# A change to a kernel

A Trainium2 kernel in raw Bass. Each change is traced through the code before it is run; then its result is given, and at the end why.

## The inputs

From the reference program:

~~~python
D_MODEL = 1024
BATCH = 1
SEQ = 512
DEPTH = 1
CHUNK = 64
N_PREV_CHUNKS = 8
BAND_CHUNKS = N_PREV_CHUNKS + 1
N_HEADS = 16
HEAD_DIM = 64
D_ATTN = N_HEADS * HEAD_DIM
D_CONV = D_MODEL
CONV_WIDTH = 3
MAX_REL = 256
D_FF = 4 * D_MODEL
N_BRANCHES = 2
EPS = 1e-6
NEG_INF = -1e30
DEPTH_2 = 2
F32 = jnp.float32
N_MIXERS = 4
GRID_W = 64
MEM_LEN = 256
NORM_EPS = 1e-6
ATT_HEADS = 16
ATT_KV_HEADS = 4
ATT_HEAD_DIM = D_MODEL // ATT_HEADS
ATT_Q_W = ATT_HEADS * ATT_HEAD_DIM
ATT_KV_W = ATT_KV_HEADS * ATT_HEAD_DIM
ROPE_THETA = 10000.0
WINDOW = 128
ATT_BLOCK = 128
NA_ROWS_MAX = 8
NA_COLS = 16
NA_QCOLS = 16
NA_KCOLS = NA_QCOLS + NA_COLS
X_HEADS = 4
X_HEAD_DIM = 128
X_W = X_HEADS * X_HEAD_DIM
HG_KEY_DIM = 128
HG_HEADS = D_MODEL // HG_KEY_DIM
HG_VAL_DIM = D_MODEL // HG_HEADS
HG_W = HG_HEADS * HG_KEY_DIM
HG_CHUNK = 16
SSM_INNER = 2 * D_MODEL
SSM_HEAD_DIM = 64
SSM_HEADS = SSM_INNER // SSM_HEAD_DIM
SSM_GROUPS = 8
SSM_HEADS_PER_GROUP = SSM_HEADS // SSM_GROUPS
def setup_inputs(seed=0):
    out = dict(first_inputs(seed))
    for name, value in second_inputs(seed + 1).items():
        if name != "x":
            out[name + "_2"] = value
    return out
def setup_inputs(seed=0):
    import zlib
    import numpy as np
    out = dict(_drawn_inputs(seed))
    spreads = {}
    factors = {'q_norm_g': 8.0,
     'k_norm_g': 8.0,
     'conv_b': 4.901,
     'b_gate': 8.0,
     'mem_norm_g_2': 4.602,
     'a_sink_2': 8.0,
     'b_lb_logits_2': 60.632,
     'ffn_conv_b_2': 4.283,
     'b_norm_g_2': 8.0}
    for name, (base, spread) in spreads.items():
        noise = np.random.default_rng([zlib.crc32(name.encode()), seed]).standard_normal(out[name].shape)
        drawn = base * np.exp(spread * noise) if base else spread * noise
        out[name] = jnp.asarray(drawn.astype(out[name].dtype))
    for name, factor in factors.items():
        out[name] = (out[name] * factor).astype(out[name].dtype)
    return out
~~~

## The kernel

This version passes the check below. Parts that the changes do not touch are left out, as marked.

~~~python
import itertools
from contextlib import ExitStack
import numpy as np
import concourse.bass as bass
from concourse import mybir
F32 = mybir.dt.float32
F32R = mybir.dt.float32r
ALU = mybir.AluOpType
ACT = mybir.ActivationFunctionType
P = 128
T = 512
D = 1024
DT = D // P
BLOCKS = T // P
# ... lines 15 to 17 left out
RING = 6
SLOT_TILES = 8
BANKS = 4
# ... lines 21 to 23 left out
TURN = 4
P_BUFS = 2 * TURN
EXT_W = 640
MEM = 256
KV_HEADS = 4
X_HEADS = 4
FF2 = 2816 // P
HG_HEADS, HG_CHUNK = 8, 16
CHUNKS = T // HG_CHUNK
BLOCK_CHUNKS = P // HG_CHUNK
TOKENS = ["q0", "q1", "k0", "k1", "v0", "v1"]
PLACED = {"conv": [0, 1] * 12, "a_in": [1, 2, 3, 0, 6, 1, 2, 3, 0, 1, 2, 3, 0, 1, 0, 1],
          "memk0": [0, 1, 0, 1], "memv0": [0, 1], "memk1": [0, 1, 0, 1], "memv1": [0, 1], "last1": [4, 5, 6, 7]}
WIDE = {"up0": (6,), "ffn_in0": (4, 5, 6), "ffn_in1": (4, 5, 6), "a_out": (4,), "b_in": (6, 5), "b_out": (4,)}
# ... lines 38 to 72 left out
        self.name, self.cbs, self.kt = name, cbs, kt
        self.first_slot, self.first_cb, self.prev = first_slot, first_cb, prev
        self.slots = cbs * kt // SLOT_TILES
        self.lead = name in LEAD
        self.free = None
    def made(self, c):
        if self.lead and c < BANKS:
            return self.first_slot + BANKS * self.kt // SLOT_TILES
        if self.kt % SLOT_TILES == 0:
            return c * (self.kt // SLOT_TILES) + self.first_slot + self.kt // SLOT_TILES
        return self.first_slot + ((c + 1) * self.kt - 1) // SLOT_TILES + 1
def place_accumulators(stages, names):
    last, turn = {}, 0
    for name in names:
        st = stages[name]
        st.banks, st.before = [], []
# ... lines 89 to 103 left out
        self.eng, self.own, self.count, self.last = eng, own, {}, None
    def wait(self):
        if self.last is not None:
            self.eng.wait_ge(*self.last)
    def __call__(self, ins, sem=None):
        sem = self.own if sem is None else sem
        ins.then_inc(sem, 1)
        self.count[sem] = self.count.get(sem, 0) + 1
        self.last = (sem, self.count[sem])
        return self.last
def f32(ap):
    return ap.bitcast(F32)
class Joined:
    def __init__(self, first, tiles, second):
        self.first, self.tiles, self.second = first, tiles, second
    def __getitem__(self, index):
        _, k, cols = index
        return self.first[:, k, cols] if k < self.tiles else self.second[:, k - self.tiles, cols]
class Unit:
    def __init__(self, q, k, width, bias, scale, sink, v, out_part, out_cols, last, dst, bank, blocks, at=0, heads_bias=None):
        self.q, self.k, self.width, self.bias, self.scale, self.sink = q, k, width, bias, scale, sink
        self.first = 3 * P - width if sink else 0
        self.v, self.out_part, self.out_cols, self.last, self.dst = v, out_part, out_cols, last, dst
        self.heads_bias, self.bank, self.at, self.blocks = heads_bias, bank, at, blocks
def build(nc, stream, x_in, mem_in, consts_in, rope_in, params_in, masks_in, ext_in, out):
    stages = {}
    slot = cb = 0
    prev = None
    for name, cbs, kt in STAGES:
# ... lines 133 to 138 left out
    with ExitStack() as ctx:
        def sem(name):
            return ctx.enter_context(nc.semaphore(name))
        KB = 1024
# ... lines 143 to 146 left out
        w_lo = sb("w_lo", [RING, SLOT_TILES, P], 0, F32R)
        w_hi = sb("w_hi", [RING, SLOT_TILES, P], 24 * KB, F32R)
        x_res = sb("x_res", [DT, T], 48 * KB)
        h_hi = sb("h_hi", [DT, T], 64 * KB, F32R)
        h_lo = sb("h_lo", [DT, T], 80 * KB, F32R)
        consts = sb("consts", [CONST_W], 96 * KB)
        at = 96 * KB + -(-4 * CONST_W // 32) * 32
# ... lines 154 to 157 left out
        small = {}
# ... lines 159 to 167 left out
        at = (at + 511) // 512 * 512
        ROPE_AT = at
        rope = sb("rope", [2, T], at)
        ffn_tmp = sb("ffn_tmp", [2, T], at)
        at += 4 * KB
        rstd_in = sb("rstd_in", [T], at)
# ... lines 174 to 178 left out
        square = ar("square", [2, T], 70)
        x_squares = ar("x_squares", [DT, T], 0)
        rms = ar("rms", [T], 74)
        rstd = ar("rstd", [T], 56)
# ... lines 183 to 207 left out
        o_lo2 = ar("o_lo2", [12, T], 0, F32R)
        o_hi2 = ar("o_hi2", [12, T], 24, F32R)
        o_hi3 = Joined(ar("o_hi_x", [X_HEADS - 1, T], 84, F32R), X_HEADS - 1,
                       Joined(ar("o_hi_x3", [1, T], 24, F32R), 1, sb("o_hi_heads", [HG_HEADS, T], 80 * KB, F32R)))
# ... lines 212 to 219 left out
        y_all = sb("y_all", [DT, T], 64 * KB)
        hid_hi = ar("hid_hi", [FF2, T], 0, F32R)
        hid_lo = ar("hid_lo", [FF2, T], 44, F32R)
# ... lines 223 to 238 left out
        def const(name, n=P):
            c = CONST_COLS[name]
            return consts[:, c:c + n]
        def param(name, i=0):
            c = PARAM_COLS[name]
            return params[:, c + i:c + i + 1]
        acc = [ctx.enter_context(nc.psum_tensor(f"acc{i}", [P, T], F32)) for i in range(BANKS)]
        ps_s = [ctx.enter_context(nc.psum_tensor(f"ps_s{i}", [P, T], F32)) for i in range(2)]
        ps_t = ctx.enter_context(nc.psum_tensor("ps_t", [P, T], F32))
        ps_o = ctx.enter_context(nc.psum_tensor("ps_o", [P, T], F32))
# ... lines 249 to 261 left out
        split_made = sem("split_made")
        slot_done = sem("slot_done")
        for s in stages.values():
            s.free = sem(f"free_{s.name}")
        place_accumulators(stages, [name for name, _, _ in STAGES if name not in TOKENS])
        banks = [*acc, *ps_s, ps_o, ps_t]
        SCORE_BANKS = [4, 5, 2, 3]
# ... lines 269 to 272 left out
        h_ready = sem("h_ready")
        x_hi_made = sem("x_hi_made")
# ... lines 275 to 285 left out
        hid_ready = sem("hid_ready")
        x_ready = sem("x_ready")
# ... lines 288 to 294 left out
        u_hi_made = sem("u_hi_made")
        hid_made = sem("hid_made")
        hid_hi_made = sem("hid_hi_made")
# ... lines 298 to 303 stand in the diff
        vt_done = sem("vt_done")
        v_ready = sem("v_ready")
        rope_half = sem("rope_half")
        s_ready = sem("s_ready")
        s_used = sem("s_used")
# ... lines 309 to 313 left out
        o_taken = sem("o_taken")
# ... lines 315 to 372 left out
        for layer in range(2):
# ... lines 374 to 394 left out
        after = lambda turn_: turn_ + (turn_ % TURN != TURN - 1)
# ... lines 396 to 399 left out
        HEAD_TILES = [0, 8, 18, 26, 36, 40]
# ... lines 401 to 403 left out
        def token_free(i):
            before = [j for j in range(i) if TOKEN_BANKS[j] == TOKEN_BANKS[i]]
            return (stages[TOKENS[before[-1] // BLOCKS]].free, before[-1] % BLOCKS + 1) if before else None
        def token_made(i):
            g, b = divmod(i, BLOCKS)
# ... lines 409 to 414 stand in the diff
        ACT_SLOTS = range(stages["b_in"].first_slot + 11, stages["b_out"].first_slot + 7)
        block = ctx.enter_context(nc.Block())
        @block.sync
        def _(sp):
            sp.dma_start(w_raw[:, 0, :], stream[0]).then_inc(loaded[0], 16)
            for i, part in enumerate(map(slice, X_CUTS[:-1], X_CUTS[1:])):
                sp.dma_start(x_res[:, part, :], x_in[:, part, :]).then_inc(x_loaded[i], 16)
# ... lines 422 to 431 left out
            for b in range(BLOCKS):
                for first in (0, DT // 2):
                    cols, tiles = slice(b * P, (b + 1) * P), slice(first, first + DT // 2)
# ... lines 435 to 461 left out
            for name, tiles in {"ffn_in0": 4 * DT, "b_in": 5 * DT, "ffn_in1": 6 * DT}.items():
# ... lines 463 to 468 left out
        def _(pe):
            n = {"sq": 0, "y": 0, "rms": 0, "v": 0, "unit": 0, "o": 0, "copied": 0, "h": 0, "x": 0}
            t_free = []
            def out_free():
                if n["copied"]:
                    pe.wait_ge(o_copied, n["copied"])
                if n["o"]:
                    pe.wait_ge(o_taken, n["o"])
# ... lines 477 to 480 left out
            def three_passes(st, ps, s, t, x_hi, x_lo, k, cols, done=1):
                hi, lo = w_hi[:, s, t, :], w_lo[:, s, t, :]
                nc.tensor.matmul(ps, hi, x_hi[:, k, 0:cols], start=(k == 0), stop=False)
                nc.tensor.matmul(ps, hi, x_lo[:, k, 0:cols], start=False, stop=False)
                mm = nc.tensor.matmul(ps, lo, x_hi[:, k, 0:cols], start=False, stop=(k == st.kt - 1))
                if t == SLOT_TILES - 1 and done:
                    mm.then_inc(slot_done, done)
            def bank_free(st, c):
                if st.before[c] is not None:
                    before, i = st.before[c]
                    pe.wait_ge(before.free, i + 1)
                elif st.name == "conv":
                    pe.wait_ge(stages["v1"].free, c + 3)
                elif st.name == "gate":
                    pe.wait_ge(s_used, n["unit"])
                elif c == BANKS and st.name not in ("a_out", "b_out"):
                    pe.wait_ge(s_used, n["unit"])
                    out_free()
            def products(st, c, x_hi, x_lo, ready=None):
                bank_free(st, c)
                for k in range(st.kt):
                    tile = c * st.kt + k
                    if tile % SLOT_TILES == 0:
                        pe.wait_ge(split_made, st.first_slot + tile // SLOT_TILES + 1)
                    if ready is not None:
                        ready(k)
                    three_passes(st, banks[st.banks[c]][:], (st.first_slot + tile // SLOT_TILES) % RING,
                                 tile % SLOT_TILES, x_hi, x_lo, k, T)
            def lead_step(st, k, x_hi, x_lo, cols=T, done=1):
                for c in range(BANKS):
                    tile = k * BANKS + c
                    if k == 0:
                        bank_free(st, c)
                    if tile % SLOT_TILES == 0:
# ... lines 515 to 539 stand in the diff
                for tile in range(first, end):
                    c, k = divmod(tile, st.kt)
                    if k == 0:
                        bank_free(st, c)
                    if tile % SLOT_TILES == 0:
                        pe.wait_ge(split_made, st.first_slot + tile // SLOT_TILES + 1)
                    three_passes(st, banks[st.banks[c]][:, 0:cols], (st.first_slot + tile // SLOT_TILES) % RING,
                                 tile % SLOT_TILES, x_hi, x_lo, k, cols, done)
            def block_at(st, c, x_hi, x_lo):
                block_tiles(st, c * st.kt, (c + 1) * st.kt, x_hi, x_lo)
            def looped(st, body, x_hi, x_lo, ready=None, then=None):
                if st.lead:
                    lead(st, x_hi, x_lo, ready, then)
                else:
                    for j in range(body):
                        products(st, j, x_hi, x_lo, ready if j == 0 else None)
                for c in range(body, st.cbs):
                    block_at(st, c, x_hi, x_lo)
            def waits_for(sem_, first):
                return lambda k: pe.wait_ge(sem_, first + k + 1)
# ... lines 560 to 564 left out
                nc.tensor.matmul(ps_t[:, 0:cols], ones, sq[:, n["sq"] % sq.shape[1], 0:cols],
                                 start=(i == 0), stop=(i == tiles - 1)).then_inc(sq_used, 1)
# ... lines 567 to 575 left out
                nc.tensor.matmul(ps_t[:, 0:cols], const("ones"), rstd_in[:, 0:cols], start=True, stop=True).then_inc(x_summed, 1)
# ... lines 577 to 584 left out
                    mm = nc.tensor.transpose(ps_t[:, b * P:(b + 1) * P], src[:, b * P:(b + 1) * P], const("ident"))
# ... lines 586 to 604 left out
                            mm = nc.tensor.transpose(ps_t[:, cols], src[:, b * P:(b + 1) * P], const("ident"))
# ... lines 606 to 612 left out
                        mm = nc.tensor.transpose(ps_t[:, b * P:(b + 1) * P], src[:, b * P:(b + 1) * P], const("ident"))
# ... lines 614 to 692 left out
                        mm = nc.tensor.transpose(ps_t[:, b * P:(b + 1) * P], rms[:, b * P:(b + 1) * P], const("ident"))
                    mm.then_inc(rms_turned, 1)
            def turn_tokens(g, at):
                if at in (2, 4, 6, 8):
# ... lines 697 to 700 left out
                    for c in range(BANKS):
                        cols = slice(c * P, (c + 1) * P)
                        mm = nc.tensor.transpose(ps_t[:, cols], qk_tok[:, i % 2, cols], const("ident"))
# ... lines 704 to 719 left out
            for c in range(st.cbs):
                if c % 2 == 0:
                    products(st, c, o_hi1, o_lo1, ready=waits_for(o_ready, 0) if c == 0 else None)
                else:
                    products(st, c, y_hi, y_lo, ready=waits_for(y_ready, 0) if c == 1 else None)
            looped(stages["out"], 4, h_hi, h_lo, ready=waits_for(m_ready, 0))
            for half in range(2):
# ... lines 727 to 763 stand in the diff
                for b in blocks:
                    cols = slice(b * P, (b + 1) * P)
                    if s == 0 and st.name == "last0":
                        bank_free(st, b)
                    for half in range(2):
                        k = 2 * s + half
                        if b == 0 and st.name == "last0":
                            pe.wait_ge(hid_ready, FF2 + k + 1)
# ... lines 772 to 775 left out
                        mm = nc.tensor.matmul(out_, hid_hi[:, k, cols], lo, start=False, stop=(k == st.kt - 1))
# ... lines 777 to 780 left out
            def last_turn(b):
                for half in range(2):
                    bank = banks[stages["last0"].banks[2 * (b % 2) + half]]
# ... lines 784 to 788 left out
                    for i in range(DT // 2):
                        mm = nc.tensor.transpose(bank[:, i * P:(i + 1) * P], last_o[:, b % 2, half, i * P:(i + 1) * P], const("ident"))
                    mm.then_inc(last_turned, 1)
            def last_blocks():
# ... lines 793 to 799 left out
                        last_slot(st, s, [b])
                    if b:
                        last_turn(b - 1)
# ... lines 803 to 809 stand in the diff
                block_tiles(st, (BANKS + 1) * DT + DT // 2, (BANKS + 2) * DT, h_hi, h_lo)
                for c in range(BANKS + 2, st.cbs):
                    block_at(st, c, h_hi, h_lo)
                n["h"] += DT
                if layer:
                    last_blocks()
                    return
                st = stages["ffn_out0"]
                for c in range(st.cbs - 1):
                    if c == 0:
# ... lines 820 to 830 stand in the diff
                if k == 6:
                    n["rms"] += 1
                    n["x"] += 1
                    take_t(rms_ready, n["rms"])
                    pe.wait_ge(x_total, n["x"])
                    nc.tensor.matmul(ps_t[:, 0:MEM], const("ones"), mem_sq[:, 0, 0:MEM], start=True, stop=True)
                    for b in range(MEM // P):
                        mm = nc.tensor.matmul(ps_t[:, MEM + b:MEM + b + 1], mem_sq[:, 0, b * P:(b + 1) * P], const("ones")[:, 0:1],
                                              start=True, stop=True)
                    mm.then_inc(x_summed, 1)
# ... lines 841 to 882 left out
            def out_lead(k):
                pe.wait_ge(o_ready, DT + k + 1)
                if k == 0:
                    pe.wait_ge(s_used, len(units1) + X_FIRST)
# ... lines 887 to 892 left out
            pe.wait_ge(s_used, n["unit"])
            lead_tiles = BANKS * st.kt
            block_tiles(st, lead_tiles, lead_tiles + 4, o_hi2, o_lo2)
# ... lines 896 to 905 stand in the diff
                    first = (X_HEADS + 5 * h) * DT
                    at, end = first + HEAD_TILES[j], first + HEAD_TILES[j + 1]
                    if j == 2 and h > 1:
                        block_tiles(st, at, at + 4, h_hi, h_lo)
# ... lines 910 to 965 left out
                    mm = nc.tensor.transpose(ps_t[:, b * P:(b + 1) * P], hg_block_k[d][:, b * P:(b + 1) * P], const("ident"))
# ... lines 967 to 980 left out
                nc.tensor.matmul(ps_t[:], const("ones"), ffn_tmp[:, 0, :], start=True, stop=True).then_inc(sq_used, 1)
# ... lines 982 to 1026 left out
            head_out(HG_HEADS - 1)
            block_tiles(st, lead_tiles, lead_tiles + 3, o_hi3, o_lo2)
            head_sum(HG_HEADS - 1)
# ... lines 1030 to 1036 stand in the diff
            n = {"sq": 0, "y": 0, "rms": 0, "unit": 0, "rstd": 0, "x": 0, "next": 0}
            def squared(src, cols=T, sq=square):
                bufs = sq.shape[1]
                if n["sq"] >= bufs:
                    act.wait_ge(sq_used, n["sq"] - bufs + 1)
                nc.scalar.activation(sq[:, n["sq"] % bufs, 0:cols], src, ACT.Square).then_inc(sq_ready, 1)
                n["sq"] += 1
            def post_norm(st, sq=square):
                for i in range(DT):
                    if i < 3:
                        act.wait_ge(sq_used, n["sq"])
                    else:
# ... lines 1049 to 1062 stand in the diff
                    act.wait_ge(rms_used, n["rms"])
                nc.scalar.activation(dst[:, 0:cols], ps_t[:, 0:cols], ACT.Sqrt, scale=scale, bias=eps).then_inc(rms_ready, 1)
                n["rms"] += 1
            def x_half(i, gain, dst=None):
                nc.scalar.activation(h_hi[:, i, :] if dst is None else dst, x_res[:, i, :], ACT.Copy, scale=gain(i)).then_inc(x_hi_made, 1)
            def x_square(i, dst=None):
                if dst is None:
                    if i >= 2:
                        act.wait_ge(x_sq_used, (DT - 1) * (n["x"] // DT - 1) + i - 1)
                    dst = square[:, i % 2, :]
                nc.scalar.activation(dst, x_res[:, i, :], ACT.Square).then_inc(x_sq, 1)
                n["x"] += 1
            def x_root():
                root(n["x"] // DT, 1.0 / D, small["eps_d"][:], summed=x_summed)
# ... lines 1077 to 1092 left out
                def take(i):
                    u, b = units[i], (u0 + i) % TURN
                    act.wait_ge(pt_made, u0 + i + 1)
                    if u0 + i >= TURN:
                        act.wait_ge(pv_done, u0 + i // TURN * TURN)
                    nc.scalar.activation(p_t[:, b, turned(i):turned(i) + u.width], ps_t[:, 0:u.width], ACT.Copy).then_inc(pt_ready, 1)
# ... lines 1099 to 1195 left out
            for i in range(2 * HALF):
# ... lines 1197 to 1199 left out
                if i == HALF:
                    act.wait_ge(slot_done, stages["down0"].made(DT - 1))
                act.wait_ge(u_squared, i + 1)
                nc.scalar.activation(u_hi[:, i % HALF, :], t_, ACT.Copy).then_inc(u_hi_made, 1)
# ... lines 1204 to 1206 left out
            def gelus(layer):
                for i in range(FF2):
                    act.wait_ge(conv_ready, layer * FF2 + i + 1)
                    t_ = ffn_tmp[:, i % 2, :]
# ... lines 1211 to 1230 stand in the diff
                x_square(i)
            act.wait_ge(mem_loaded, 16)
            for i in range(DT // 2):
                nc.scalar.activation(mem_sq[:, i, :], mem[:, 2 * i:2 * i + 2, :].rearrange("p a n -> p (a n)"), ACT.Square).then_inc(x_sq, 2)
# ... lines 1235 to 1238 left out
            for i in range(10):
# ... lines 1240 to 1243 left out
                for a in range(0, P, quarter):
                    b = a + quarter if a % HEAD_DIM == 0 else a - quarter
                    nc.scalar.activation(ps_s[i % 2][a:a + quarter, :], banks[st.banks[i]][b:b + quarter, :], ACT.Copy,
                                         scale=-size if b > a else size).then_inc(rope_half, 1)
            def mem_halves(tiles):
                for i in tiles:
                    nc.scalar.activation(mem_hi[:, i, :], mem[:, i, :], ACT.Copy, scale=param("mem_g", i)).then_inc(x_hi_made, 1)
            def take_memory(layer):
                st_ = stages[f"memv{layer}"]
                act.wait_ge(slot_done, st_.first_slot + st_.slots)
                for b in range(MEM // P):
                    nc.scalar.activation(mem_v[layer][:, b, :], banks[st_.banks[b]][:], ACT.Copy,
                                         scale=small["rstd_mem"][:, MEM + b:MEM + b + 1]).then_inc(st_.free, 1)
            also = {2 * i: lambda i=i: mem_halves([i]) for i in range(DT)}
            for layer in range(2):
# ... lines 1259 to 1268 stand in the diff
                if 0 <= h < HG_HEADS:
                    act.wait_ge(st.free, X_HEADS + 5 * h + j + 1)
                    t_ = hg_in[h % 2][:, j, :]
                    nc.scalar.activation(t_, t_, func).then_inc(done, 1)
# ... lines 1273 to 1278 left out
            def head_logs(h):
                for d in range(2):
# ... lines 1281 to 1283 left out
                    nc.scalar.activation(f_, f_, ACT.Ln, scale=small["one_less"][:, i:i + 1],
                                         bias=small["lower"][:, i:i + 1]).then_inc(hg_ln, 1)
# ... lines 1286 to 1369 left out
                    head_forget(h + 1)
            head_keys(HG_HEADS - 1, 1)
# ... lines 1372 to 1378 stand in the diff
                if BLOCKS * half + b >= 2:
                    act.wait_ge(last_sum, BLOCKS * half + b - 1)
                nc.scalar.activation(ffn_tmp[:, b % 2, :], bank, ACT.Square, accum_out=last_sums[:, BLOCKS * half + b:BLOCKS * half + b + 1]).then_inc(last_sum, 1)
            for b in range(BLOCKS):
                if b < BLOCKS - 1:
                    act.wait_ge(last_made, b + 1)
                else:
                    act.wait_ge(slot_done, stages["last0"].first_slot + stages["last0"].slots)
# ... lines 1387 to 1390 left out
            for b in range(BLOCKS):
# ... lines 1392 to 1394 left out
                nc.scalar.activation(last_rms[:, b:b + 1], last_sums[:, BLOCKS + b:BLOCKS + b + 1], ACT.Sqrt, scale=1.0 / D,
                                     bias=last_rms[:, BLOCKS + b:BLOCKS + b + 1]).then_inc(last_root, 1)
# ... lines 1397 to 1401 left out
        def _(dve):
# ... lines 1403 to 1422 left out
            def x_rest(i, gain, dst=None, part=None):
                n["x_hi"] += 1
                dve.wait_ge(x_hi_made, n["x_hi"])
                step.wait()
                step(nc.vector.scalar_tensor_tensor(h_lo[:, i, :] if dst is None else dst, x_res[:, i, :], gain(i),
                                                    f32(h_hi[:, i, :] if part is None else part), ALU.mult, ALU.subtract), h_ready)
            def x_sum(i):
# ... lines 1430 to 1432 left out
                done = x_sq_used if i < DT - 1 else x_total
# ... lines 1434 to 1437 left out
            def x_sums():
                for i in range(1, DT):
                    dve.wait_ge(x_sq, n["x"] + i + 1)
                    step.wait()
# ... lines 1442 to 1470 stand in the diff
                step(nc.vector.tensor_copy(dst, banks[st.banks[c]][:]), st.free)
            def take_y(st, sq):
                for i in range(DT):
                    if i < DT - 1:
                        take(st, i, y_all[:, i, :])
                    if i >= 2:
# ... lines 1477 to 1484 stand in the diff
                step.wait()
                src, by = banks[st.banks[c]][:, 0:cols], rstd_of[:, 0:cols]
                if factor is None:
# ... lines 1488 to 1717 left out
            def conv_mlp(layer, next_gain, summed=True):
# ... lines 1719 to 1737 left out
                def hidden_rest(i):
                    dve.wait_ge(hid_hi_made, layer * FF2 + i + 1)
# ... lines 1740 to 1743 left out
                    if i:
                        hidden_rest(i - 1)
                    hidden(i)
# ... lines 1747 to 1753 stand in the diff
                    if i % (DT // 2) == 0:
                        dve.wait_ge(last_turned, 2 * b + i // (DT // 2) + 1)
                    bank, at = banks[stages["last0"].banks[2 * (b % 2) + i // (DT // 2)]], i % (DT // 2) * P
                    step.wait()
                    step(nc.vector.scalar_tensor_tensor(x_res[:, i, cols], bank[:, at:at + P], param("norm_g", 56 + i), x_res[:, i, cols],
                                                        ALU.mult, ALU.add), last_x)
            def last_blocks():
# ... lines 1761 to 1763 left out
                for b in range(BLOCKS):
# ... lines 1765 to 1770 left out
                    step(nc.vector.tensor_scalar(last_o[:, b % 2, 1, :], banks[stages["last1"].banks[b]][:], last_inv[:, b:b + 1], None, ALU.mult),
                         last_scaled[1])
                    if b:
# ... lines 1774 to 1781 stand in the diff
                split(o2[:, i, :], o_hi[:, i, 0:T], o_lo2[:, i, :], o_ready)
            for i in range(1, DT // 2):
                dve.wait_ge(x_sq, n["x"] + 2 * i + 2)
# ... lines 1785 to 2030 left out
    half = HEAD_DIM // 2
# ... lines 2032 to 2060 left out
    cols = np.concatenate([np.arange(h * HEAD_DIM, (h + 1) * HEAD_DIM) for h in perm])
    a_in, a_out, b_out = a["a_w_in_2"][0], a["a_w_out_2"][0], a["b_w_out_2"][0]
    a_in = np.concatenate([a_in[:, cols], a_in[:, D:]], 1)
    a_out = np.concatenate([a_out[cols], a_out[D:]], 0)
    b_in = weight_tiles(a["b_w_in_2"][0]).reshape(-1, DT, P, P)
    b_in = [b_in[40 + i] for i in range(X_HEADS)] + [b_in[8 * part + h] for h in range(HG_HEADS) for part in range(5)]
# ... lines 2067 to 2073 left out
    tiles = np.concatenate([np.asarray(o).reshape(-1, P, P) for o in order])
    at = 0
    for name, cbs, kt in STAGES:
# ... lines 2077 to 2102 left out
~~~

## The check

Each version is built for the chip and then run in the instruction-level simulator with its race detector on. The run must end, and the outputs must be finite and agree with the reference within bounds. A version can fail by a data race, a semaphore race, a deadlock, NaN or inf, wrong values, a read of memory that it has not written, or a refusal by the build. The simulator fills memory that was never written with NaN and refuses most reads of bytes that still belong to an earlier tile.

## Change 1, to the kernel above

~~~diff
--- before.py
+++ after.py
@@ -298,6 +298,15 @@
         y_sq = sem("y_sq")
         y_sq_used = sem("y_sq_used")
         y_sum = sem("y_sum")
+        ya_made = sem("ya_made")
+        ya_sq = sem("ya_sq")
+        ya_sum = sem("ya_sum")
+        ra_ready = sem("ra_ready")
+        ra_used = sem("ra_used")
+        ya_rstd = sem("ya_rstd")
+        xa_ready = sem("xa_ready")
+        xa_made = sem("xa_made")
+        ha_ready = sem("ha_ready")
         y_rstd = sem("y_rstd")
         rms_ready = sem("rms_ready")
         rms_used = sem("rms_used")
@@ -409,6 +418,8 @@
             st = stages[TOKENS[g]]
             return (tok_made, (BLOCKS - 1) * g + b + 1) if b < BLOCKS - 1 else (slot_done, st.first_slot + st.slots)
         LAST_SLOTS = 4
+        HALVES = (slice(0, T // 2), slice(T // 2, T))
+        SPLIT = 3
         last_y = y_all[:, 0:BLOCKS, :]
         last_o = y_all[:, BLOCKS:2 * BLOCKS, :].rearrange("p (b h) n -> p b h n", b=2)
         last_sums, last_rms, last_inv = small["head_sums"], small["head_root"], small["head_inv"]
@@ -515,25 +526,40 @@
                         pe.wait_ge(split_made, st.first_slot + tile // SLOT_TILES + 1)
                     three_passes(st, banks[st.banks[c]][:, 0:cols], (st.first_slot + tile // SLOT_TILES) % RING,
                                  tile % SLOT_TILES, x_hi, x_lo, k, cols, done)
-            def lead_first(st, x_hi, x_lo, halves, ready):
-                pe.wait_ge(split_made, st.first_slot + 1)
-                pe.wait_ge(x_hi_made, DT * halves + 1)
-                s = st.first_slot % RING
+            def half_lead(st, k, half, border, first):
+                cols = HALVES[half]
+                made, ready, at = (x_hi_made, h_ready, first) if half else (xa_made, ha_ready, SPLIT * border)
+                if k % 2 == 0:
+                    pe.wait_ge(split_made, st.first_slot + k // 2 + 1)
+                pe.wait_ge(made, at + k + 1)
+                s, t = (st.first_slot + k // 2) % RING, BANKS * (k % 2)
                 for c in range(BANKS):
-                    bank_free(st, c)
-                    ps = banks[st.banks[c]][:]
-                    nc.tensor.matmul(ps, w_hi[:, s, c, :], x_hi[:, 0, :], start=True, stop=False)
-                    nc.tensor.matmul(ps, w_lo[:, s, c, :], x_hi[:, 0, :], start=False, stop=False)
-                ready(0)
+                    if k == 0 and half == 0:
+                        bank_free(st, c)
+                    ps = banks[st.banks[c]][:, cols]
+                    nc.tensor.matmul(ps, w_hi[:, s, t + c, :], h_hi[:, k, cols], start=(k == 0), stop=False)
+                    nc.tensor.matmul(ps, w_lo[:, s, t + c, :], h_hi[:, k, cols], start=False, stop=False)
+                pe.wait_ge(ready, at + k + 1)
                 for c in range(BANKS):
-                    nc.tensor.matmul(banks[st.banks[c]][:], w_hi[:, s, c, :], x_lo[:, 0, :], start=False, stop=False)
-            def lead(st, x_hi, x_lo, ready, then=None, halves=None):
+                    mm = nc.tensor.matmul(banks[st.banks[c]][:, cols], w_hi[:, s, t + c, :], h_lo[:, k, cols], start=False, stop=False)
+                if half and k % 2:
+                    mm.then_inc(slot_done, 1)
+            def border_lead(st, border):
+                first = n["h"]
+                half_lead(st, 0, 0, border, first)
+                border_sums()
+                half_lead(st, 1, 0, border, first)
+                border_rstd()
+                half_lead(st, 2, 0, border, first)
+                for k in range(SPLIT):
+                    half_lead(st, k, 1, border, first)
+                for k in range(SPLIT, st.kt):
+                    pe.wait_ge(h_ready, first + k + 1)
+                    lead_step(st, k, h_hi, h_lo)
+            def lead(st, x_hi, x_lo, ready, then=None):
                 for k in range(st.kt):
-                    if k == 0 and halves is not None:
-                        lead_first(st, x_hi, x_lo, halves, ready)
-                    else:
-                        ready(k)
-                        lead_step(st, k, x_hi, x_lo)
+                    ready(k)
+                    lead_step(st, k, x_hi, x_lo)
                     if then is not None:
                         then(k)
             def block_tiles(st, first, end, x_hi, x_lo, cols=T, done=1):
@@ -727,37 +753,64 @@
                 looped(stages[f"up{half}"], 4, up_hi, up_lo, ready=waits_for(h_ready, n["h"]), then=early_norm)
                 looped(stages[f"down{half}"], 4, u_hi, u_lo, ready=waits_for(u_ready, half * HALF))
             n["h"] += DT
-            def square_sums(src, last):
-                for b in range(BLOCKS):
+            def half_sums(src, half, last):
+                for b in (2 * half, 2 * half + 1):
                     mm = nc.tensor.matmul(ps_t[:, b:b + 1], src[:, b * P:(b + 1) * P], const("ones")[:, 0:1],
-                                          start=False, stop=last and b == BLOCKS - 1)
+                                          start=False, stop=last and b % 2 == 1)
                 return mm
-            def turning(st, count):
-                bank_free(st, 0)
-                for _ in range(count):
-                    nc.tensor.matmul(banks[st.banks[0]][:, 0:P], const("ones"), const("ident"), start=True, stop=True)
-            def last_block(st, x_hi, x_lo, sq, then):
-                tiles = st.cbs * st.kt
-                block_tiles(st, tiles - st.kt, tiles - 3, x_hi, x_lo)
+            def half_zero(half):
+                nc.tensor.matmul(ps_t[:, 2 * half:2 * half + 2], const("ones"), small["zero"][:].to_broadcast([P, 2]), start=True, stop=False)
+            def half_rstd(half, bank):
+                for b in (2 * half, 2 * half + 1):
+                    mm = nc.tensor.matmul(bank[:, b * P:(b + 1) * P], rstd[:, b:b + 1].to_broadcast([P, P]), const("ident"), start=True, stop=True)
+                return mm
+            def half_tiles(st, first, end, half, x_hi, x_lo):
+                cols = HALVES[half]
+                bank = ps_s[1] if half else banks[st.banks[DT - 1]]
+                for k in range(first, end):
+                    tile = (DT - 1) * st.kt + k
+                    if k == 0 and half == 0:
+                        bank_free(st, DT - 1)
+                    if k == 0 or tile % SLOT_TILES == 0:
+                        pe.wait_ge(split_made, st.first_slot + tile // SLOT_TILES + 1)
+                    at, t = (st.first_slot + tile // SLOT_TILES) % RING, tile % SLOT_TILES
+                    nc.tensor.matmul(bank[:, cols], w_hi[:, at, t, :], x_hi[:, k, cols], start=(k == 0), stop=False)
+                    nc.tensor.matmul(bank[:, cols], w_hi[:, at, t, :], x_lo[:, k, cols], start=False, stop=False)
+                    mm = nc.tensor.matmul(bank[:, cols], w_lo[:, at, t, :], x_hi[:, k, cols], start=False, stop=(k == st.kt - 1))
+                    if half and t == SLOT_TILES - 1:
+                        mm.then_inc(slot_done, 1)
+                return mm
+            def last_block(st, x_hi, x_lo, sq):
+                tiles = st.kt
+                half_tiles(st, 0, tiles - 3, 0, x_hi, x_lo)
                 n["rms"] += 1
                 n["y"] += 1
+                border.update(st=st, sq=sq[:, (DT - 1) % 2, :])
                 take_t(rms_ready, n["rms"])
                 pe.wait_ge(y_sq_used, (DT - 2) * n["y"])
-                nc.tensor.matmul(ps_t[:, 0:BLOCKS], const("ones"), small["zero"][:].to_broadcast([P, BLOCKS]), start=True, stop=False)
-                square_sums(rstd_in, False)
-                block_tiles(st, tiles - 3, tiles, x_hi, x_lo)
-                turning(then, 4)
+                half_zero(0)
+                half_sums(rstd_in, 0, False)
+                half_tiles(st, tiles - 3, tiles, 0, x_hi, x_lo).then_inc(ya_made, 1)
+                pe.wait_ge(s_used, n["unit"])
+                out_free()
+                half_tiles(st, 0, 3, 1, x_hi, x_lo)
+                pe.wait_ge(ya_sq, n["y"])
+                half_sums(border["sq"], 0, True).then_inc(ya_sum, 1)
+                half_tiles(st, 3, 6, 1, x_hi, x_lo)
+                pe.wait_ge(ra_used, n["y"])
+                half_rstd(0, ps_o).then_inc(ya_rstd, 1)
+                half_tiles(st, 6, tiles, 1, x_hi, x_lo)
+            def border_sums():
+                half_zero(1)
+                half_sums(rstd_in, 1, False)
                 pe.wait_ge(y_sq, DT * n["y"])
-                square_sums(sq[:, (DT - 1) % 2, :], True).then_inc(y_sum, 1)
-                turning(then, 2)
-                out_free()
+                half_sums(border["sq"], 1, True).then_inc(y_sum, 1)
+            def border_rstd():
+                pe.wait_ge(border["st"].free, DT)
                 pe.wait_ge(rms_used, n["rms"])
-                for b in range(BLOCKS):
-                    mm = nc.tensor.matmul(ps_o[:, b * P:(b + 1) * P], rstd[:, b:b + 1].to_broadcast([P, P]), const("ident"),
-                                          start=True, stop=True)
-                mm.then_inc(y_rstd, 1)
-                turning(then, 9)
+                half_rstd(1, ps_s[1]).then_inc(y_rstd, 1)
                 n["o"] += 1
+            border = {}
             def last_slot(st, s, blocks):
                 slot = st.first_slot + s
                 pe.wait_ge(split_made, slot + 1)
@@ -803,7 +856,7 @@
                 last_turn(BLOCKS - 1)
             def conv_mlp(layer):
                 st = stages[f"ffn_in{layer}"]
-                lead(st, h_hi, h_lo, waits_for(h_ready, n["h"]), halves=4 + 2 * layer)
+                border_lead(st, 2 * layer)
                 block_at(st, BANKS, h_hi, h_lo)
                 block_tiles(st, (BANKS + 1) * DT, (BANKS + 1) * DT + DT // 2, h_hi, h_lo)
                 summed_norm()
@@ -820,11 +873,11 @@
                         products(st, 0, hid_hi, hid_lo, ready=waits_for(hid_ready, 0))
                     else:
                         block_at(st, c, hid_hi, hid_lo)
-                last_block(st, hid_hi, hid_lo, ffn_tmp, stages["b_in"])
-            def mixer_out(st, x_hi, then, first=BANKS):
+                last_block(st, hid_hi, hid_lo, ffn_tmp)
+            def mixer_out(st, x_hi, first=BANKS):
                 for c in range(first, st.cbs - 1):
                     block_at(st, c, x_hi, o_lo2)
-                last_block(st, x_hi, o_lo2, square, then)
+                last_block(st, x_hi, o_lo2, square)
             st = stages["a_in"]
             def both_norms(k):
                 early_norm(k)
@@ -896,10 +949,10 @@
             for k in range(len(A_OUT_TURNS), st.kt):
                 out_lead(k)
             block_tiles(st, lead_tiles + 4, lead_tiles + st.kt, o_hi2, o_lo2)
-            mixer_out(st, o_hi2, stages["ffn_in0"], BANKS + 1)
+            mixer_out(st, o_hi2, BANKS + 1)
             conv_mlp(0)
             st = stages["b_in"]
-            lead(st, h_hi, h_lo, waits_for(h_ready, n["h"]), halves=5)
+            border_lead(st, 1)
             n["h"] += DT
             def head_in(h, j):
                 if h < HG_HEADS:
@@ -1030,7 +1083,7 @@
             block_tiles(st, lead_tiles + 3, lead_tiles + early, o_hi3, o_lo2, done=0)
             out_lead(11, done=1 + early // SLOT_TILES)
             block_tiles(st, lead_tiles + early, lead_tiles + st.kt, o_hi3, o_lo2)
-            mixer_out(st, o_hi3, stages["ffn_in1"], BANKS + 1)
+            mixer_out(st, o_hi3, BANKS + 1)
             conv_mlp(1)
         @block.scalar
         def _(act):
@@ -1049,14 +1102,15 @@
                         act.wait_ge(y_sq_used, (DT - 2) * n["y"] + i - 2)
                     if i < DT - 1:
                         act.wait_ge(st.free, i + 1)
-                        src = y_all[:, i, :]
-                    else:
-                        nc.scalar.activation(small["root_warm"][:], small["eps_d"][:], ACT.Sqrt)
-                        act.wait_ge(slot_done, st.made(i))
-                        src = banks[st.banks[i]][:]
-                    nc.scalar.activation(sq[:, i % 2, :] if i else ps_t[:], src, ACT.Square).then_inc(y_sq, 1)
+                        nc.scalar.activation(sq[:, i % 2, :] if i else ps_t[:], y_all[:, i, :], ACT.Square).then_inc(y_sq, 1)
                 n["y"] += 1
-                root(n["y"], 1.0 / D, small["eps_d"][:], BLOCKS, summed=y_sum)
+                nc.scalar.activation(small["root_warm"][:], small["eps_d"][:], ACT.Sqrt)
+                act.wait_ge(ya_made, n["y"])
+                nc.scalar.activation(sq[:, (DT - 1) % 2, HALVES[0]], banks[st.banks[DT - 1]][:, HALVES[0]], ACT.Square).then_inc(ya_sq, 1)
+                act.wait_ge(ya_sum, n["y"])
+                if n["rms"]:
+                    act.wait_ge(rms_used, n["rms"])
+                nc.scalar.activation(rms[:, 0:2], ps_t[:, 0:2], ACT.Sqrt, scale=1.0 / D, bias=small["eps_d"][:]).then_inc(ra_ready, 1)
             def root(sums, scale, eps, cols=T, dst=rms, summed=sq_used):
                 act.wait_ge(summed, sums)
                 if n["rms"]:
@@ -1211,20 +1265,28 @@
                     nc.scalar.activation(t_, t_, ACT.Gelu_apprx_tanh).then_inc(gelu_ready, 1)
                     act.wait_ge(hid_made, layer * FF2 + i + 1)
                     nc.scalar.activation(hid_hi[:, i, :], t_, ACT.Copy).then_inc(hid_hi_made, 1)
-            def next_input(gain, summed=True):
+            def next_input(st, gain, sq=square):
                 first = DT * n["next"]
+                def first_half(i):
+                    act.wait_ge(xa_ready, SPLIT * (n["y"] - 1) + i + 1)
+                    nc.scalar.activation(h_hi[:, i, HALVES[0]], x_res[:, i, HALVES[0]], ACT.Copy, scale=gain(i)).then_inc(xa_made, 1)
                 n["next"] += 1
+                first_half(0)
+                first_half(1)
+                act.wait_ge(slot_done, st.made(DT - 1))
+                nc.scalar.activation(sq[:, (DT - 1) % 2, HALVES[1]], ps_s[1][:, HALVES[1]], ACT.Square).then_inc(y_sq, 1)
+                first_half(2)
+                act.wait_ge(y_sum, n["y"])
+                nc.scalar.activation(rms[:, 2:4], ps_t[:, 2:4], ACT.Sqrt, scale=1.0 / D, bias=small["eps_d"][:]).then_inc(rms_ready, 1)
+                n["rms"] += 1
                 for i in range(DT):
                     act.wait_ge(x_ready, first + i + 1)
-                    x_half(i, gain)
-                    if summed:
-                        x_square(i, x_squares[:, i, :] if i else ps_t[:])
+                    if i < SPLIT:
+                        nc.scalar.activation(h_hi[:, i, HALVES[1]], x_res[:, i, HALVES[1]], ACT.Copy, scale=gain(i)).then_inc(x_hi_made, 1)
                     else:
-                        squared(x_res[:, i, :])
-                if summed:
-                    x_root()
-                else:
-                    root(n["sq"], 1.0 / D, small["eps_d"][:])
+                        x_half(i, gain)
+                    x_square(i, x_squares[:, i, :] if i else ps_t[:])
+                x_root()
             for i in range(DT):
                 act.wait_ge(stages["down1"].free, i + 1)
                 x_half(i, lambda i: param("norm_g", i))
@@ -1259,10 +1321,10 @@
                 also[after(side_done(f"memv{layer}", 0))] = lambda layer=layer: take_memory(layer)
             attention(units_win + units_x[0], probs2, probs2_t, also)
             post_norm(stages["a_out"])
-            next_input(lambda i: param("norm_g", 16 + i))
+            next_input(stages["a_out"], lambda i: param("norm_g", 16 + i))
             gelus(0)
             post_norm(stages["ffn_out0"], sq=ffn_tmp)
-            next_input(lambda i: param("norm_g", 32 + i))
+            next_input(stages["ffn_out0"], lambda i: param("norm_g", 32 + i), ffn_tmp)
             st = stages["b_in"]
             v0 = 2
             def head_act(h, j, func, done):
@@ -1372,7 +1434,7 @@
             head_square(HG_HEADS - 1)
             head_root()
             post_norm(stages["b_out"])
-            next_input(lambda i: param("norm_g", 48 + i))
+            next_input(stages["b_out"], lambda i: param("norm_g", 48 + i))
             gelus(1)
             def last_square(half, b):
                 bank = banks[stages[f"last{half}"].banks[b]][:]
@@ -1442,29 +1504,61 @@
                     step(nc.vector.tensor_tensor(ps_t[:] if i < DT - 1 else rstd_in[:], ps_t[:], x_squares[:, i, :], ALU.add),
                          x_total if i == DT - 1 else None)
                 n["x"] += DT
-            def add_norm(gain, next_gain=None, summed=True):
+            def add_norm(st, gain, next_gain):
                 n["y"] += 1
                 n["rms"] += 1
+                spread = (ps_o, ps_s[1])
+                def scaled_y(i, half):
+                    cols = HALVES[half]
+                    step.wait()
+                    step(nc.vector.scalar_tensor_tensor(ps_s[0][:, cols], y_all[:, i, cols], gain(i), spread[half][:, cols], ALU.mult, ALU.mult),
+                         o_taken if i == DT - 1 and half else None)
+                def add(i, half):
+                    step.wait()
+                    cols = HALVES[half] if i < SPLIT else slice(0, T)
+                    step(nc.vector.tensor_tensor(x_res[:, i, cols], ps_s[0][:, cols], x_res[:, i, cols], ALU.add), x_ready if half else xa_ready)
+                def rest(i, half):
+                    if i >= SPLIT:
+                        x_rest(i, next_gain)
+                        return
+                    cols = HALVES[half]
+                    if half:
+                        n["x_hi"] += 1
+                        dve.wait_ge(x_hi_made, n["x_hi"])
+                    else:
+                        dve.wait_ge(xa_made, SPLIT * (n["y"] - 1) + i + 1)
+                    step.wait()
+                    step(nc.vector.scalar_tensor_tensor(h_lo[:, i, cols], x_res[:, i, cols], next_gain(i), f32(h_hi[:, i, cols]),
+                                                        ALU.mult, ALU.subtract), h_ready if half else ha_ready)
+                def inverse(half, used):
+                    at = slice(2 * half, 2 * half + 2)
+                    step.wait()
+                    step(nc.vector.reciprocal(rstd[:, at], rms[:, at]), used)
+                dve.wait_ge(ra_ready, n["y"])
+                inverse(0, ra_used)
+                dve.wait_ge(ya_rstd, n["y"])
+                scaled_y(0, 0)
+                for i in range(SPLIT):
+                    add(i, 0)
+                    if i + 1 < SPLIT:
+                        scaled_y(i + 1, 0)
+                        rest(i, 0)
+                dve.wait_ge(y_sq, DT * n["y"])
+                step.wait()
+                step(nc.vector.tensor_copy(y_all[:, DT - 1, HALVES[1]], ps_s[1][:, HALVES[1]]), st.free)
+                rest(SPLIT - 1, 0)
                 dve.wait_ge(rms_ready, n["rms"])
-                step.wait()
-                step(nc.vector.reciprocal(rstd[:, 0:BLOCKS], rms[:, 0:BLOCKS]), rms_used)
+                inverse(1, rms_used)
                 dve.wait_ge(y_rstd, n["y"])
-                def scaled_y(i):
-                    step.wait()
-                    step(nc.vector.scalar_tensor_tensor(ps_s[i % 2][:], y_all[:, i, :], gain(i), ps_o[:], ALU.mult, ALU.mult),
-                         o_taken if i == DT - 1 else None)
-                def rest(i):
-                    if next_gain is not None:
-                        x_rest(i, next_gain)
-                scaled_y(0)
-                for i, after in zip(range(DT), [*range(1, DT), None]):
-                    step.wait()
-                    step(nc.vector.tensor_tensor(x_res[:, i, :], ps_s[i % 2][:], x_res[:, i, :], ALU.add), x_ready)
-                    if after is not None:
-                        scaled_y(after)
-                    rest(i)
-                if next_gain is not None and summed:
-                    x_sums()
+                scaled_y(0, 1)
+                for i in range(DT):
+                    add(i, 1)
+                    if i + 1 < DT:
+                        if i + 1 >= SPLIT:
+                            scaled_y(i + 1, 0)
+                        scaled_y(i + 1, 1)
+                    rest(i, 1)
+                x_sums()
             def take(st, c, dst):
                 dve.wait_ge(slot_done, st.made(c))
                 step.wait()
@@ -1477,8 +1571,9 @@
                         dve.wait_ge(y_sq, DT * n["y"] + i)
                         step.wait()
                         step(nc.vector.tensor_tensor(ps_t[:] if i < DT - 1 else rstd_in[:], ps_t[:], sq[:, (i - 1) % 2, :], ALU.add), y_sq_used)
-                dve.wait_ge(y_sq, DT * (n["y"] + 1))
-                take(st, DT - 1, y_all[:, DT - 1, :])
+                dve.wait_ge(ya_sq, n["y"] + 1)
+                step.wait()
+                step(nc.vector.tensor_copy(y_all[:, DT - 1, HALVES[0]], banks[st.banks[DT - 1]][:, HALVES[0]]))
             def scaled(st, c, dst, factor=None, rstd_of=rstd_in):
                 cols = dst.shape[-1]
                 dve.wait_ge(slot_done, st.made(c))
@@ -1747,7 +1842,7 @@
                 hidden_rest(FF2 - 1)
                 if layer == 0:
                     take_y(stages["ffn_out0"], ffn_tmp)
-                    add_norm(lambda i: param("norm_g", 24 + i), next_gain, summed)
+                    add_norm(stages["ffn_out0"], lambda i: param("norm_g", 24 + i), next_gain)
             def last_add(b):
                 cols = slice(b * P, (b + 1) * P)
                 for i in range(DT):
@@ -1774,8 +1869,9 @@
                         last_add(b - 1)
                 last_add(BLOCKS - 1)
             def mixer_out(layer):
-                take_y(stages["ab"[layer] + "_out"], square)
-                add_norm(lambda i: param("norm_g", 32 * layer + 8 + i), lambda i: param("norm_g", 32 * layer + 16 + i))
+                st = stages["ab"[layer] + "_out"]
+                take_y(st, square)
+                add_norm(st, lambda i: param("norm_g", 32 * layer + 8 + i), lambda i: param("norm_g", 32 * layer + 16 + i))
             def split_out(i, o_hi, taken=None):
                 if taken is not None:
                     dve.wait_ge(o_copied, taken)
~~~

### Trace

1. The hunks in order.
- Nine semaphores are added: `ya_made`, `ya_sq`, `ya_sum`, `ra_ready`, `ra_used`, `ya_rstd`, `xa_ready`, `xa_made`, `ha_ready`.
- `HALVES` (columns 0:256 and 256:512) and `SPLIT = 3` are added.
- `lead_first` becomes `half_lead` and `border_lead`, on lead banks 0..3, `h_hi`, `h_lo` and `slot_done`.
- `square_sums`, `turning` and the old `last_block` become half versions on ps_t, ps_o, ps_s[1] and the stage's last bank.
- `conv_mlp`, `b_in` and `mixer_out` call the new forms.
- ACT `post_norm` squares only the first half of tile 7. `next_input` squares the second half and makes h_hi in halves.
- DVE `add_norm` and the tail of `take_y` work by halves.

2. Stage geometry. `o_lo2` has 12 tiles and `o_hi3` joins 3+1+8 = 12. `out_lead(11, ...)` is followed directly by the remaining block tiles, so k runs 0..11. This gives kt = 12 for a_out and b_out. `hid_hi` has FF2 = 22 tiles, so ffn_out0 has kt = 22. The last block is c = DT-1 = 7.

3. Weight slots in the new `last_block` of a_out. Block 6 holds tiles 72..83 and block 7 tiles 84..95. Slot 10 holds tiles 80..87 and slot 11 tiles 88..95. Block 7 therefore starts in the middle of slot 10, at t = 4, and tile 87 (k = 3) closes that slot. Six ring slots hold the two slots read twice, so rereading them in half 1 needs nothing reloaded.

4. Who signals slot 10? In `half_tiles` the line is `if half and t == SLOT_TILES - 1: mm.then_inc(slot_done, 1)`. The half-0 pass over k = 0..8 covers tile 87 but adds nothing. Block 6 goes through `block_at` and ends at tile 83, t = 3, which adds nothing for slot 10 either. After the half-0 pass `slot_done` stands at first_slot + 10. In the removed code `block_tiles(st, tiles - st.kt, tiles - 3, ...)` ran tiles 84..92 with the increment at 87, giving first_slot + 11 at this point.

5. Who needs first_slot + 11? DVE `take_y` runs `take(st, i, y_all[:, i, :])` for i = 0..6, and `take` opens with `dve.wait_ge(slot_done, st.made(c))`. For c = 6, `self.lead and c < BANKS` is false and 12 % 8 is not 0. So made = first_slot + (7*12 - 1)//8 + 1 = first_slot + 11. Neighbouring trips: c = 5 gives 71//8 + 1 = 9, already met, and c = 4 gives 59//8 + 1 = 8. Only the take of tile 6 depends on slot 10.

6. Can PE reach tile 87 in half 1 without that take? After half 0 of k = 0..8, PE runs `pe.wait_ge(y_sq_used, (DT - 2) * n["y"])`, which is 6 for the first norm. Only `take_y` makes these increments, one per trip i = 2..7. By the end of trip 5 there are four. Trip 6 first calls `take(st, 6, ...)`, which stops on `slot_done`. Its own y_sq_used increment stands after that call, and the sixth comes in trip 7. PE therefore stays at 4 < 6.

7. The tile-87 increment stands in `half_tiles(st, 3, 6, 1, ...)`. That call is later in PE program order than the y_sq_used wait, and also than `pe.wait_ge(ya_sq, n["y"])`. A wait holds back the later matmuls of that queue. The TensorE lookahead that the Trainium skill describes pulls weight loads ahead and keeps matmuls in program order, so it cannot supply this completion increment. The cycle is: DVE take(6) waits for PE tile 87 in half 1; PE half 1 waits for y_sq_used = 6; the sixth increment waits for DVE take(6).

8. Could another engine break the cycle? ACT `post_norm` squares tile 6 only after `act.wait_ge(st.free, i + 1)` = 7, and `st.free` number 7 is incremented by the same blocked take. ACT stops there, before `ya_sq`. The completion of slot 10 is signalled by the PE matmul, and loading or splitting the weights does not stand in for it. b_out has the same geometry.

9. ffn_out0 checked separately. Block 7 is tiles 154..175. made(6) = first_slot + 153//8 + 1 = first_slot + 20, that is slot 19, tiles 152..159. Tile 159 is k = 5 of block 7, again signalled only in half 1, after the y_sq_used wait. The same cycle would occur there.

10. Other places: the written bits in `half_lead`. For half 0, k = 0 uses `start=(k == 0)` on columns 0:256 of each lead bank; k = 1 and 2 add. Then half 1 with k = 0 uses start=True on columns 256:512 of the same bank. The Trainium skill's PSUM page says such a matmul clears the written bits of the whole 2 KiB bank on the quadrants it writes. Are the bits of columns 0:256 set again before the next full-width product? Half 1 with k = 1 and 2 touches only columns 256:512. `lead_step` at k = 3 then writes all 512 columns without start. Columns 0:256 find clear bits and overwrite, so their products for k = 0..2 are lost. On a chip this would give wrong values in ffn_in0, b_in and ffn_in1, but it comes after the first `last_block`.

11. The small sums in ps_t. `half_zero(0)` starts the group of columns 0:2, and `ya_sum` closes it. `half_zero(1)` clears the bank's bits only in `border_sums`, after group 0 has its final sums. Clearing leaves data in place, so ps_t[:, 0:2] could still be read properly. This one closes. `half_rstd` uses single start-and-stop products, so nothing accumulates across its column blocks.

12. Counts of the new squares. `post_norm` makes seven y_sq increments and `next_input` the eighth, so DT per norm still holds. The wait `y_sq_used ... + i - 2` at i = 7 remains ahead of the half-0 write of sq slot 1; it covers the DVE read of square 5. No fault is found there.

13. Weighing. The first fault met is at the end of a_out: a wait on the half-full slot 10, whose only signal was moved behind a wait that this very take must satisfy. It depends on no timing. The cleared written bits in the lead banks are a second fault and lie behind it. The forecast is a hang, with PE on y_sq_used, DVE on slot_done and ACT on `st.free`.

Verdict before the run: it deadlocks (chance of passing: 3 in 100).

### Result

The version deadlocked.

~~~text
DeadlockException: Deadlock detected!
simulate(): machine quiescent with 39 timeline(s) still parked — deadlock:
  core 0 I-10672: parked on SemWait { wait: SyncWait { sync_type: semaphore, id: 182, ant_name: Some("y_sq_used"), wait_mode: sem_ge_imm, wait_value: Some(6), wait_reg: None }, receive_overhead_ns: 29 }
  core 0 I-17886: parked on SemWait { wait: SyncWait { sync_type: semaphore, id: 144, ant_name: Some("free_a_out"), wait_mode: sem_ge_imm, wait_value: Some(7), wait_reg: None }, receive_overhead_ns: 8 }
~~~

## Trying a fix

Steps 4 to 8 found it: PE is parked on `y_sq_used` at 6, ACT on `free_a_out` at 7. Block 6 needs a signal that leaves slot 10 held for half 1; `ya_made` can give it. Step 10's cleared bits in `half_lead` are mended too.

~~~diff
--- before.py
+++ after.py
@@ -538,5 +538,5 @@
                         bank_free(st, c)
                     ps = banks[st.banks[c]][:, cols]
-                    nc.tensor.matmul(ps, w_hi[:, s, t + c, :], h_hi[:, k, cols], start=(k == 0), stop=False)
+                    nc.tensor.matmul(ps, w_hi[:, s, t + c, :], h_hi[:, k, cols], start=(k == 0 and half == 0), stop=False)
                     nc.tensor.matmul(ps, w_lo[:, s, t + c, :], h_hi[:, k, cols], start=False, stop=False)
                 pe.wait_ge(ready, at + k + 1)
@@ -778,4 +778,6 @@
                     nc.tensor.matmul(bank[:, cols], w_hi[:, at, t, :], x_lo[:, k, cols], start=False, stop=False)
                     mm = nc.tensor.matmul(bank[:, cols], w_lo[:, at, t, :], x_hi[:, k, cols], start=False, stop=(k == st.kt - 1))
+                    if k == 0 and not half:
+                        mm.then_inc(ya_made, 1)
                     if half and t == SLOT_TILES - 1:
                         mm.then_inc(slot_done, 1)
@@ -1106,5 +1108,5 @@
                 n["y"] += 1
                 nc.scalar.activation(small["root_warm"][:], small["eps_d"][:], ACT.Sqrt)
-                act.wait_ge(ya_made, n["y"])
+                act.wait_ge(ya_made, 2 * n["y"])
                 nc.scalar.activation(sq[:, (DT - 1) % 2, HALVES[0]], banks[st.banks[DT - 1]][:, HALVES[0]], ACT.Square).then_inc(ya_sq, 1)
                 act.wait_ge(ya_sum, n["y"])
@@ -1560,6 +1562,6 @@
                     rest(i, 1)
                 x_sums()
-            def take(st, c, dst):
-                dve.wait_ge(slot_done, st.made(c))
+            def take(st, c, dst, made=None):
+                dve.wait_ge(*(made or (slot_done, st.made(c))))
                 step.wait()
                 step(nc.vector.tensor_copy(dst, banks[st.banks[c]][:]), st.free)
@@ -1567,5 +1569,5 @@
                 for i in range(DT):
                     if i < DT - 1:
-                        take(st, i, y_all[:, i, :])
+                        take(st, i, y_all[:, i, :], (ya_made, 2 * n["y"] + 1) if i == DT - 2 else None)
                     if i >= 2:
                         dve.wait_ge(y_sq, DT * n["y"] + i)
~~~

The first half-0 product follows block 6 in PE order and precedes the `y_sq_used` wait, so its increment frees the take without releasing slot 10. `ya_made` now rises by two per norm, and both waits count that. Half 1 of the lead finds bits cleared by half 0 and overwrites, leaving columns 0:256 intact. The risks are the unseen counts, chiefly `n["h"]` against `x_hi_made`, and the early reuse of `ps_s[1]`. Chance of passing: 72 in 100.

The patched version passed the check.

The pass confirms that the circular wait is gone, and the patched version was not run on a chip. No run tested the `half_lead` line alone, so its need is argued from the written-bit rule and not proven. The patch cures the fault and keeps both half passes, with slot 10 held until half 1. The signal stands on the last of the three products of block 7's first tile, not on the first product. The take of tile 6 waits for that tile, where the kernel before the change made it wait for tile 87 in a_out, the fourth tile of block 7.

## Why change 1 failed

The deciding rule comes from the code's waits and program order, together with the Trainium skill's statement that matmuls start and complete in program order ("TensorE: Matmul & The Clock Gate"): an increment cannot answer a wait that must pass before its own matmul may issue. Before the change, `block_tiles(st, tiles - st.kt, tiles - 3, ...)` signalled tile 87 ahead of that PE wait. A chip would hang on the same circular wait (not run).

The trace in hindsight. Steps 4 to 7 decided it, and they hold. The message bears out steps 6 and 8; that DVE is parked on `slot_done` is inferred. Recounting ffn_out0 agrees with step 9, but that cycle was not run before the repair. Step 10's cleared written bits were not reached by the failing run, and the patched version changed that line together with the signal, so no run shows the wrong values it predicts. The kt of 12 in step 2 was inferred from buffer shapes, because the `STAGES` table is left out.

To carry over. When a pass over weight tiles is split in two and the slot signal moves to the second pass, recount each wait on that slot counter, including those of the neighbouring block that shares a slot, against the waits now standing before the signal.
